# A change to a kernel

A Trainium2 kernel in Tile. Each change is traced through the code before it is run; then its result is given, and at the end why.

## The inputs

From the reference program:

~~~python
D_MODEL = 1024
BATCH = 1
SEQ = 256
DEPTH = 2
PLE_DIM = 256
N_ATTN_HEADS = 4
ATTN_HALF_DIM = 64
ATTN_V_DIM = 2 * ATTN_HALF_DIM
ATTN_WIDTH = N_ATTN_HEADS * 2 * ATTN_HALF_DIM
N_RWKV_HEADS = 8
RWKV_HEAD_DIM = 64
RWKV_WIDTH = N_RWKV_HEADS * RWKV_HEAD_DIM
DECAY_LORA = 64
AAA_LORA = 64
GATE_LORA = 128
RWKV_COLS = 3 * RWKV_WIDTH + DECAY_LORA + AAA_LORA + GATE_LORA
N_BRANCHES = 2
IN_COLS = 3 * ATTN_WIDTH + RWKV_COLS + N_BRANCHES * D_MODEL
D_FF = -(-8 * D_MODEL // (3 * 256)) * 256
NUM_BUCKETS = 32
MAX_DISTANCE = 128
Q_BLOCK = 128
NORM_EPS = 1e-6
SUBLN_EPS = 1e-5
GN_EPS = 64e-5
kernel_name = "hybrid_diffattn_rwkv7_gated_block"
_drawn_inputs = setup_inputs
def setup_inputs(seed: int = 0) -> dict:
    key = jax.random.key(seed)
    ks = iter(jax.random.split(key, 40))
    nrm = lambda shape, scale: jax.random.normal(next(ks), shape, jnp.float32) * scale
    gain = lambda shape: 1.0 + nrm(shape, 0.02)
    L, D = DEPTH, D_MODEL
    return {
        "x": nrm((BATCH, SEQ, D), 1.0),
        "p": nrm((DEPTH, BATCH, SEQ, PLE_DIM), 1.0),
        "rel_bias": nrm((NUM_BUCKETS, N_ATTN_HEADS, 2), 0.5),
        "norm_mix": gain((L, D)),
        "w_in": nrm((L, D, IN_COLS), D ** -0.5),
        "lam_q1": nrm((L, ATTN_HALF_DIM), 0.1),
        "lam_k1": nrm((L, ATTN_HALF_DIM), 0.1),
        "lam_q2": nrm((L, ATTN_HALF_DIM), 0.1),
        "lam_k2": nrm((L, ATTN_HALF_DIM), 0.1),
        "attn_subln": gain((L, ATTN_V_DIM)),
        "rwkv_mu": jax.random.uniform(next(ks), (L, RWKV_COLS), jnp.float32, 0.0, 1.0),
        "rwkv_w0": jax.random.uniform(next(ks), (L, RWKV_WIDTH), jnp.float32, -6.0, -1.0),
        "rwkv_w2": nrm((L, DECAY_LORA, RWKV_WIDTH), 0.1 * DECAY_LORA ** -0.5),
        "rwkv_a0": nrm((L, RWKV_WIDTH), 0.5),
        "rwkv_a2": nrm((L, AAA_LORA, RWKV_WIDTH), 0.5 * AAA_LORA ** -0.5),
        "rwkv_g2": nrm((L, GATE_LORA, RWKV_WIDTH), GATE_LORA ** -0.5),
        "rwkv_kk": 0.85 + nrm((L, RWKV_WIDTH), 0.05),
        "rwkv_ka": 1.0 + nrm((L, RWKV_WIDTH), 0.05),
        "rwkv_rk": nrm((L, N_RWKV_HEADS, RWKV_HEAD_DIM), 0.1),
        "rwkv_lnx_w": gain((L, RWKV_WIDTH)),
        "rwkv_lnx_b": nrm((L, RWKV_WIDTH), 0.02),
        "w_out_attn": nrm((L, ATTN_WIDTH, D), ATTN_WIDTH ** -0.5),
        "w_out_rwkv": nrm((L, RWKV_WIDTH, D), RWKV_WIDTH ** -0.5),
        "w_out": nrm((L, D, D), D ** -0.5),
        "norm_ffn": gain((L, D)),
        "w_ffn_gate": nrm((L, D, D_FF), D ** -0.5),
        "w_ffn_up": nrm((L, D, D_FF), D ** -0.5),
        "w_ffn_down": nrm((L, D_FF, D), D_FF ** -0.5),
        "norm_ple": gain((L, D)),
        "w_ple": nrm((L, PLE_DIM, D), PLE_DIM ** -0.5),
        "w_ple_gate": nrm((L, D, D), D ** -0.5),
        "norm_final": gain((D,)),
    }
def setup_inputs(seed=0):
    import zlib
    import numpy as np
    out = dict(_drawn_inputs(seed))
    spreads = {}
    factors = {'attn_subln': 5.231,
     'rwkv_w2': 8.0,
     'rwkv_kk': 3.964,
     'rwkv_ka': 2.772,
     'rwkv_lnx_w': 7.861,
     'rwkv_lnx_b': 6.96,
     'norm_ffn': 3.266,
     'norm_ple': 8.0,
     'norm_final': 2.887}
    for name, (base, spread) in spreads.items():
        noise = np.random.default_rng([zlib.crc32(name.encode()), seed]).standard_normal(out[name].shape)
        drawn = base * np.exp(spread * noise) if base else spread * noise
        out[name] = __import__('jax').numpy.asarray(drawn.astype(out[name].dtype))
    for name, factor in factors.items():
        out[name] = (out[name] * factor).astype(out[name].dtype)
    return out
~~~

## The kernel

This version passes the check below. Parts that the changes do not touch are left out, as marked.

~~~python
import math
from contextlib import ExitStack
import numpy as np
import concourse.bass as bass
import concourse.tile as tile
from concourse import mybir
from concourse._compat import with_exitstack
F32 = mybir.dt.float32
F32R = mybir.dt.float32r
I32 = mybir.dt.int32
AF = mybir.ActivationFunctionType
ALU = mybir.AluOpType
AX = mybir.AxisListType
P = 128
D = 1024
T = 256
L = 2
KT = D // P
DFF = 2816
NF = DFF // P
# ... lines 21 to 26 stand in the diff
K_ID, K_J, K_TRI, K_MG, K_M1, K_IND, K_BO, K_ONE, K_LT, K_GE, K_P0, K_P1, K_EYE = (
    0, 128, 256, 384, 512, 576, 578, 706, 834, 835, 836, 837, 838)
NCST = 838 + 256
def w_in_order():
    rw = [12 + i for i in (12, 13, 4, 5, 6, 7, 0, 1, 2, 3, 8, 9, 10, 11)]
    return rw, list(range(0, 8)), list(range(26, 42))
@with_exitstack
def trunk(ctx: ExitStack, tc: tile.TileContext, x_in, p_in, ws, par, lora, cst, fin, relb, onehot, out):
    nc = tc.nc
    V, A, G, PE = nc.vector, nc.scalar, nc.gpsimd, nc.tensor
    cp = ctx.enter_context(tc.tile_pool(name="cp", bufs=1))
    wp = ctx.enter_context(tc.tile_pool(name="wp", bufs=3))
    sp = ctx.enter_context(tc.tile_pool(name="sp", bufs=NSLOT))
    tp = ctx.enter_context(tc.tile_pool(name="tp", bufs=2))
# ... lines 41 to 43 left out
    def nm(s):
        uid[0] += 1
        return f"{s}_{uid[0]}"
    def slot(shape, dt=F32, s="s"):
        return sp.tile(shape, dt, tag="s", name=nm(s))
    def slot8(shape, dt=F32, s="s8"):
        return sp.tile(shape, dt, tag="s8", bufs=3, name=nm(s))
    def small(shape, dt=F32, tag="sm", bufs=8):
        return tp.tile(shape, dt, tag=tag, bufs=bufs, name=nm(tag))
    def psmm():
        return ps.tile([P, 512], F32, tag="mm", bufs=3, name=nm("mm"))
    def psax():
        return ps.tile([P, 512], F32, tag="ax", bufs=5, name=nm("ax"))
    nblk = ws.shape[2] // P
    class Stream:
        def __init__(self, l):
            self.l, self.pos, self.made = l, 0, []
        def make(self):
# ... lines 62 to 68 stand in the diff
            A.copy(wh[:, :n], raw[:, :n])
            V.tensor_sub(wl[:, :n], raw[:, :n], wh[:, :n].bitcast(F32))
            self.made.append((wh, wl))
        def take(self, n):
            c, o = divmod(self.pos, BPC)
            assert o + n <= BPC
            while len(self.made) <= min(c + LEAD, (nblk - 1) // BPC):
                self.make()
            wh, wl = self.made[c]
            self.pos += n
            return wh[:, o * P:(o + n) * P], wl[:, o * P:(o + n) * P]
    def three(dst, lh, ll, rh, rl, first, last):
# ... lines 81 to 95 stand in the diff
    tri = cs[:, K_TRI:K_TRI + P]
    ind2 = cs[:, K_IND:K_IND + 2]
    bones = cs[:, K_BO:K_BO + P]
    ones = cs[:, K_ONE:K_ONE + P]
    pr = cp.tile([P, L, NPAR], F32, name="pr")
    nc.sync.dma_start(out=pr, in_=par.rearrange("l p n -> p l n"))
    gf = cp.tile([P, KT], F32, name="gf")
    nc.sync.dma_start(out=gf, in_=fin)
    xs = cp.tile([P, KT, T], F32, name="xs")
    for i in range(4):
        nc.sync.dma_start(out=xs[:, 2 * i:2 * i + 2], in_=x_in[:, 2 * i:2 * i + 2])
    def rsqrt(x, n):
        i = small([P, n], I32)
        V.tensor_scalar(out=i, in0=x.bitcast(I32), scalar1=1, scalar2=None, op0=ALU.logical_shift_right)
        y = small([P, n], I32)
        V.tensor_scalar(out=y, in0=i, scalar1=-1.0, scalar2=1597463007.0, op0=ALU.mult, op1=ALU.add)
        y = y.bitcast(F32)
        for _ in range(3):
            t = small([P, n])
            V.tensor_mul(t, y, y)
            u = small([P, n])
            V.scalar_tensor_tensor(out=u, in0=t, scalar=-0.5, in1=x, op0=ALU.mult, op1=ALU.mult)
            y2 = small([P, n])
            V.scalar_tensor_tensor(out=y2, in0=u, scalar=1.5, in1=y, op0=ALU.add, op1=ALU.mult)
            y = y2
        return y
    def rms_head(g8):
        acc = None
        hs = []
        for k in range(KT):
# ... lines 126 to 133 left out
            sq = tp.tile([P, T], F32, tag="t1", bufs=3, name=nm("sq"))
# ... lines 135 to 137 left out
            else:
                a2 = tp.tile([P, T], F32, tag="acc", bufs=2, name=nm("acc"))
                V.tensor_add(a2, acc, sq)
                acc = a2
        pt = psax()
        for tb in range(2):
            PE.matmul(pt[:, tb:tb + 1], acc[:, tb * P:(tb + 1) * P], ones[:, 0:1], start=True, stop=True)
        ms = small([P, 2])
        V.tensor_scalar(out=ms, in0=pt[:, 0:2], scalar1=1.0 / D, scalar2=1e-6, op0=ALU.mult, op1=ALU.add)
        y = rsqrt(ms, 2)
        rs = small([P, 2], tag="rs", bufs=2)
        V.tensor_copy(rs, y)
        R = tp.tile([P, 2, P], F32, tag="R", bufs=1, name=nm("R"))
        V.tensor_copy(R, rs.unsqueeze(2).broadcast_to([P, 2, P]))
        pb = psax()
        for tb in range(2):
            PE.matmul(pb[:, tb * P:(tb + 1) * P], R[:, tb], ident, start=True, stop=True)
        bc = tp.tile([P, T], F32, tag="bc", bufs=2, name=nm("bc"))
        V.tensor_copy(bc, pb[:, 0:T])
        return hs, rs, bc
    def over2(bc):
        return bc.unsqueeze(1).broadcast_to([P, 2, T])
    def split(src, scale, hi, lo):
        A.activation(hi, src, AF.Copy, scale=scale)
        V.scalar_tensor_tensor(out=lo, in0=src, scalar=scale, in1=hi.bitcast(F32),
                               op0=ALU.mult, op1=ALU.subtract)
    bias = cp.tile([P, 8, T], F32, name="bias")
    def make_bias():
        rb = slot([33, 8], F32, "rb")
        oh = slot([33, 384], F32, "oh")
# ... lines 168 to 176 left out
        for i in range(4):
            rev = slot([P, 2, T], F32, "rev")
            src = bass.AP(va.tensor, va.offset + 2 * i * 384, [[1, P], [384, 2], [1, T]])
            nc.sync.dma_start(out=rev, in_=src)
            pj = psax()
            PE.matmul(pj, cs[:, K_J:K_J + P], rev, start=True, stop=True)
            A.copy(bias[:, 2 * i:2 * i + 2], pj)
    def layer(l):
        st = Stream(l)
        pl = pr[:, l]
        rw, at, gt = w_in_order()
        lam_init = 0.8 - 0.6 * math.exp(-0.3 * l)
        lo_sb = cp.tile([P, 3, 512], F32, name=nm("lora"), tag="lora")
        nc.sync.dma_start(out=lo_sb, in_=lora[l])
        w2x, a2, g2 = lo_sb[0:65, 0], lo_sb[64:128, 1], lo_sb[:, 2]
        omu = small([P, 14], tag="omu", bufs=1)
        V.tensor_scalar(out=omu, in0=pl[:, C_MU:C_MU + 14], scalar1=-1.0, scalar2=1.0, op0=ALU.mult, op1=ALU.add)
# ... lines 194 to 197 left out
        oka = small([P, 4], tag="oka", bufs=1)
        V.tensor_scalar(out=oka, in0=pl[:, C_KA:C_KA + 4], scalar1=-0.5, scalar2=1.0, op0=ALU.mult, op1=ALU.add)
        hs, rs, bc = rms_head(pl[:, C_NM:C_NM + KT])
        lp = small([P, 2], tag="lp", bufs=1)
        V.tensor_mul(lp, pl[:, C_LAM:C_LAM + 4:2], pl[:, C_LAM + 1:C_LAM + 4:2])
        plm = psax()
        PE.matmul(plm[:, 0:2], ones, lp, start=True, stop=True)
        le = small([P, 2], tag="le", bufs=1)
        A.activation(le, plm[:, 0:2], AF.Exp)
# ... lines 207 to 247 stand in the diff
            for jj in range(2):
                for tb in range(2):
# ... lines 250 to 257 stand in the diff
            pa = psax()
            for jj in range(2):
                j = 2 * jp + jj
                PE.matmul(pa[:, jj * T:(jj + 1) * T], a2[:, j * P:(j + 1) * P], zl[64:128, 0], start=True, stop=True)
                A.activation(th[:, j], pa[:, jj * T:(jj + 1) * T], AF.Tanh, scale=0.5, bias=ha0[:, j:j + 1])
        kk = slot([P, 4, T], F32, "kk")
        kq = slot([P, 4, T], F32, "kq")
        for j in range(4):
            A.activation(kk[:, j], zk[:, j], AF.Copy, scale=pl[:, C_KK + j:C_KK + j + 1])
            V.tensor_scalar(out=kq[:, j], in0=th[:, j], scalar1=hka[:, j:j + 1], scalar2=oka[:, j:j + 1],
# ... lines 268 to 273 stand in the diff
                o = (j * 2 + tb) * 2
                PE.matmul(pss[:, o:o + 2], sqk[:, j, tb * P:(tb + 1) * P], ind2, start=True, stop=True)
        km = small([P, 16], tag="km", bufs=1)
        V.tensor_scalar(out=km, in0=pss[:, 0:16], scalar1=1e-24, scalar2=None, op0=ALU.max)
# ... lines 278 to 283 stand in the diff
            for jj in range(2):
                for tb in range(2):
                    o = ((2 * jp + jj) * 2 + tb) * 2
                    PE.matmul(pb[:, (jj * 2 + tb) * P:(jj * 2 + tb + 1) * P], KR[:, o:o + 2].rearrange("p a b -> p (a b)"),
                              ident, start=True, stop=True)
            V.tensor_mul(kn[:, 2 * jp:2 * jp + 2], kk[:, 2 * jp:2 * jp + 2], pb.rearrange("p (j t) -> p j t", j=2))
        kp = slot([P, 4, T], F32, "kp")
        V.tensor_mul(kp, zk, kq)
        def cj(ap):
# ... lines 293 to 299 stand in the diff
        V.scalar_tensor_tensor(out=nb, in0=th, scalar=1.0, in1=kn, op0=ALU.add, op1=ALU.mult)
        nbp = slot([P, 4, T], F32, "nbp")
        V.scalar_tensor_tensor(out=nbp, in0=nb, scalar=-0.5, in1=Pi, op0=ALU.mult, op1=ALU.mult)
        for ch in range(2):
            cc = slice(2 * ch, 2 * ch + 2)
# ... lines 305 to 314 stand in the diff
        G.memset(AT[64:128, :, 0:64], 0.0)
        mg = cs[:, K_MG:K_MG + P]
        for q in range(4):
            ch, q8 = q // 2, 4 * (q % 2)
            for e in range(2):
                h, oh = half[e], half[1 - e]
                pg = psax()
                for i in range(4):
                    PE.matmul(pg[:, i * P:(i + 1) * P], NK[h, 4 * q + i].rearrange("p a s -> p (a s)"),
                              RA[e][ch][h, q8 + i], start=True, stop=True)
                pg3 = pg.rearrange("p (i s) -> p i s", i=4)
                V.tensor_mul(AT[h, 4 * q:4 * q + 4, e * 64:(e + 1) * 64], pg3[h, :, 0:64],
                             mg[h, 0:64].unsqueeze(1).broadcast_to([64, 4, 64]))
                V.tensor_mul(RB[h, 4 * q:4 * q + 4], pg3[h, :, 64:128],
# ... lines 329 to 334 stand in the diff
        for ch in range(2):
            for e in range(2):
                h, oh = half[e], half[1 - e]
                pv = psax()
                for i in range(8):
                    c, j = divmod(8 * ch + i, 4)
                    PE.matmul(pv[oh, i * 64:(i + 1) * 64], zv[h, j, c * 64:(c + 1) * 64], ident[h, h],
# ... lines 342 to 354 left out
        for j in range(4):
            A.activation(rkc[:, j], rk[:, j], AF.Copy, scale=pl[:, C_RK + j:C_RK + j + 1])
        for jp in range(2):
            pb = psax()
            for jj in range(2):
                PE.matmul(pb[:, jj * T:(jj + 1) * T], bones, rkc[:, 2 * jp + jj], start=True, stop=True)
            V.tensor_mul(bo[:, 2 * jp:2 * jp + 2], zv[:, 2 * jp:2 * jp + 2], pb.rearrange("p (j t) -> p j t", j=2))
        def quad(t, q):
            h, sh = divmod(q, 2)
# ... lines 364 to 376 stand in the diff
            pd = tp.tile([P, 15, 15], F32, tag="pd", bufs=1, name=nm("pd"))
            V.tensor_mul(pd[:, 0:t, 0:t], DD[:, 0:t, 0:t].rearrange("p s c -> p c s"),
                         X[:, t:t + 1, 0:t].broadcast_to([P, t, t]))
            V.tensor_reduce(out=DD[:, t, 0:t], in_=pd[:, 0:t, 0:t], axis=AX.X, op=ALU.add)
        Ds = slot([P, 16, 64], F32, "Ds")
        Dt = slot([P, 16, 64], F32, "Dt")
# ... lines 383 to 393 stand in the diff
            G.memset(t_[0:64, :, 64:128], 0.0)
            G.memset(t_[64:128, :, 0:64], 0.0)
        m1 = cs[:, K_M1:K_M1 + 64]
        for ch in range(2):
            p8 = slice(8 * ch, 8 * ch + 8)
            pq = psax()
            for i in range(8):
                PE.matmul(pq[:, i * 64:(i + 1) * 64], AT[:, 8 * ch + i], Ds[:, 8 * ch + i], start=True, stop=True)
            pq3 = pq.rearrange("p (i s) -> p i s", i=8)
# ... lines 403 to 408 stand in the diff
            pt3 = pt.rearrange("p (i s) -> p i s", i=8)
            for e in range(2):
                h = half[e]
                V.tensor_add(T3[h, p8, h], pt3[h], Dt[h, p8])
        for e in range(2):
            G.memset(SV[e][half[e], 0:4], 0.0)
        yb = slot([P, 4, T], F32, "yb")
        lt, ge = cs[:, K_LT:K_LT + 1], cs[:, K_GE:K_GE + 1]
        def four(pt):
            return pt[:, 0:256].rearrange("p (j v) -> p j v", j=4)
        for c in range(4):
            ch, c8 = c // 2, 4 * (c % 2)
            c4 = slice(4 * c, 4 * c + 4)
            pz = psax()
            for j in range(4):
# ... lines 424 to 445 stand in the diff
                    for e in range(2):
                        PE.matmul(four(pS)[half[e], j], NT[e][:, 4 * c + j], UV[e][:, 4 * c + j], start=True, stop=True)
                S1 = tp.tile([P, 4, 64], F32, tag="S1", bufs=1, name=nm("S1"))
                n4 = slice(4 * c + 4, 4 * c + 8)
# ... lines 450 to 456 stand in the diff
            for cc in (c - 1, c):
                for e in range(2):
                    h = half[e]
                    for j in range(4):
# ... lines 461 to 468 stand in the diff
                V.scalar_tensor_tensor(out=yc[:, :, e], in0=mu[:, :, e:e + 1].broadcast_to([P, 4, 64]), scalar=1.0 / 64,
                                       in1=four(py[e]), op0=ALU.mult, op1=ALU.add)
            A.square(ys, yc)
            va = small([P, 8], tag="va", bufs=1)
            V.tensor_reduce(out=va, in_=ys.rearrange("p j e v -> p (j e) v"), axis=AX.X, op=ALU.add)
            V.tensor_scalar(out=va, in0=va, scalar1=1.0 / 64, scalar2=64e-5, op0=ALU.mult, op1=ALU.add)
# ... lines 475 to 480 stand in the diff
            for j in range(4):
                A.activation(yb[:, j, ch * P:(ch + 1) * P], pt[:, j * P:(j + 1) * P], AF.Identity,
                             scale=pl[:, C_LW + j:C_LW + j + 1], bias=pl[:, C_LB + j:C_LB + j + 1])
        V.tensor_add(yb, yb, bo)
        yg = slot([P, 4, T], F32, "yg")
        for jp in range(2):
            pgate = psax()
            for jj in range(2):
                j = 2 * jp + jj
                PE.matmul(pgate[:, jj * T:(jj + 1) * T], g2[:, j * P:(j + 1) * P], sg, start=True, stop=True)
            V.tensor_mul(yg[:, 2 * jp:2 * jp + 2], yb[:, 2 * jp:2 * jp + 2], pgate.rearrange("p (j t) -> p j t", j=2))
# ... lines 492 to 588 stand in the diff
            mh = slot([P, 4, T], F32R, "mh")
            ml = slot([P, 4, T], F32R, "ml")
            split(ta[i], 0.5, mh, ml)
            ms += [(mh[:, k], ml[:, k]) for k in range(4)]
        def residual(src, nk):
            for b in range(4):
                pm = psmm()
                for i in range(2):
                    product(pm[:, i * T:(i + 1) * T], st, src, nk)
                V.tensor_add(xs[:, 2 * b:2 * b + 2], xs[:, 2 * b:2 * b + 2], pm.rearrange("p (a t) -> p a t", a=2))
        residual(ms, KT)
        hs, rs, bc = rms_head(pl[:, C_NF:C_NF + KT])
        fs = []
        for f in range(NF):
            if f % 4 == 0:
                fh = slot([P, 4, T], F32R, "fh")
                fl = slot([P, 4, T], F32R, "fl")
# ... lines 606 to 612 stand in the diff
            V.scalar_tensor_tensor(out=t_, in0=t_, scalar=1.0, in1=gu[:, 0], op0=ALU.add, op1=ALU.mult)
            V.scalar_tensor_tensor(out=t_, in0=t_, scalar=0.5, in1=gu[:, 1], op0=ALU.mult, op1=ALU.mult)
            split(t_, 1.0, fh[:, f % 4], fl[:, f % 4])
            fs.append((fh[:, f % 4], fl[:, f % 4]))
        residual(fs, NF)
        pi = slot([P, 2, T], F32, "pi")
        nc.sync.dma_start(out=pi, in_=p_in[l])
        ph = slot([P, 2, T], F32R, "ph")
        pl_ = slot([P, 2, T], F32R, "pl")
        split(pi, 1.0, ph, pl_)
        pes = [(ph[:, k], pl_[:, k]) for k in range(2)]
        eh = [slot([P, 4, T], F32, "eh") for _ in range(2)]
        for b in range(4):
            pm = psmm()
            for i in range(2):
                product(pm[:, i * T:(i + 1) * T], st, pes, 2)
            A.activation(eh[b // 2][:, 2 * (b % 2):2 * (b % 2) + 2], pm.rearrange("p (a t) -> p a t", a=2),
                         AF.Copy, scale=0.5)
        hs, rs, bc = rms_head(pl[:, C_NP:C_NP + KT])
        for b in range(4):
# ... lines 633 to 639 stand in the diff
                                   op0=ALU.add, op1=ALU.mult)
            V.tensor_add(xs[:, 2 * b:2 * b + 2], xs[:, 2 * b:2 * b + 2], gu)
        assert st.pos == nblk
    make_bias()
    for l in range(L):
# ... lines 645 to 651 stand in the diff
        nc.sync.dma_start(out=out[:, 2 * b:2 * b + 2], in_=o)
def _blocks(w, cols=P):
    K, N = w.shape
    return w.reshape(K // P, P, N // cols, cols).transpose(1, 2, 0, 3)
def _stream(inp, l):
    wi = _blocks(inp["w_in"][l])
# ... lines 658 to 665 left out
def _params(inp, l):
    half = lambda v: np.concatenate([v, np.zeros_like(v)])[:, None]
# ... lines 668 to 679 left out
def _consts():
# ... lines 681 to 686 left out
    s, t = (i % 64)[:, None], np.arange(64)[None]
    c[:, K_MG:K_MG + 64] = s < t
    c[:, K_MG + 64:K_MG + P] = s <= t
    c[:, K_M1:K_M1 + 64] = ((s // 16) % 2 == 1) & (t // 16 == s // 16 - 1)
    c[:, K_IND] = i < 64
    c[:, K_IND + 1] = i >= 64
    c[:, K_BO:K_BO + P] = same
    c[:, K_ONE:K_ONE + P] = 1.0
    c[:, K_LT] = (i % 64) < 32
    c[:, K_GE] = (i % 64) >= 32
    c[:, K_P0] = i % 2 == 0
    c[:, K_P1] = i % 2 == 1
    c[:, K_EYE:K_EYE + 256] = np.eye(16).reshape(1, 256)
    return c
def _onehot():
    d = 255 - np.arange(384)
    n = np.maximum(d, 0)
    nf = np.maximum(n, 16).astype(np.float32)
    large = 16 + (np.log(nf / np.float32(16)) / np.float32(math.log(128 / 16)) * np.float32(16)).astype(np.int32)
    b = np.where(n < 16, n, np.minimum(large, 31))
    b = np.where(d < 0, 32, b)
    o = np.zeros((33, 384), np.float32)
    o[b, np.arange(384)] = 1.0
    return o
def kernel(**inputs):
# ... lines 712 to 727 left out
    for k in arrays:
        arrays[k] = np.ascontiguousarray(arrays[k], dtype=np.float32)
        args.append(nc.dram_tensor(k, arrays[k].shape, F32, kind="ExternalInput").ap())
    args.append(nc.dram_tensor("out", (P, KT, T), F32, kind="ExternalOutput").ap())
# ... lines 732 to 736 left out
~~~

## The check

Each version is built for the chip and then run in the instruction-level simulator with its race detector on. The run must end, and the outputs must be finite and agree with the reference within bounds. A version can fail by a data race, a semaphore race, a deadlock, NaN or inf, wrong values, a read of memory that it has not written, or a refusal by the build. The simulator fills memory that was never written with NaN and refuses most reads of bytes that still belong to an earlier tile. Tile gives a tile its slot at its first write; tiles of one tag take their slots in the order in which the code first writes them, while other ready work may be reordered; a deadlock over slots is found when the kernel is built. The race detector takes semaphore waits and drains, with what follows from them, as order. Queue order serves between TensorE's matmuls and transposes, except in the row-tile case below; on another engine it does not order a compute instruction's write after an earlier compute instruction's read, whatever the distance. It also counts as data races, when nothing orders them, two engines on one PSUM bank and 32-partition quadrant, reads included; two matmuls from different row tiles of one tiling mode into one bank and quadrant; and two Pool instructions in which different Q7 cores both read or both write the same 16 partitions, the cores being counted from each operand's start partition. A wait on an engine's compute instruction covers its earlier compute instructions. Most reads of SBUF or PSUM bytes last written under another tensor's name are refused, padding included.

## Change 1, to the kernel above

~~~diff
--- before.py
+++ after.py
@@ -21,6 +21,7 @@
 BPC = 8
 NSLOT = 22
 LEAD = 2
+FILL = 1.5
 C_NM, C_NF, C_NP, C_MU, C_A0, C_KK, C_KA, C_LW, C_LB, C_RK, C_SL, C_LAM = (
     0, 8, 16, 24, 38, 42, 46, 50, 54, 58, 62, 63)
 NPAR = 67
@@ -62,7 +63,7 @@
             i = len(self.made)
             lo = i * BPC
             n = min(BPC, nblk - lo) * P
-            raw = wp.tile([P, BPC * P], F32, tag="raw", bufs=5, name=nm("raw"))
+            raw = wp.tile([P, BPC * P], F32, tag="raw", bufs=4, name=nm("raw"))
             nc.sync.dma_start(out=raw[:, :n], in_=ws[self.l, :, lo * P:lo * P + n])
             wh = wp.tile([P, BPC * P], F32R, tag="wh", bufs=3, name=nm("wh"))
             wl = wp.tile([P, BPC * P], F32R, tag="wl", bufs=3, name=nm("wl"))
@@ -81,15 +82,24 @@
         PE.matmul(dst, lh, rh, start=first, stop=False)
         PE.matmul(dst, lh, rl, start=False, stop=False)
         PE.matmul(dst, ll, rh, start=False, stop=last)
-    def product(dst, st, hs, nk):
+    def product_g(dst, st, hs, nk):
         k = 0
         while k < nk:
-            n = min(nk - k, BPC - st.pos % BPC)
+            n = min(nk - k, BPC - st.pos % BPC, 4)
             wh, wl = st.take(n)
             for i in range(n):
                 three(dst, wh[:, i * P:(i + 1) * P], wl[:, i * P:(i + 1) * P],
                       hs[k][0], hs[k][1], k == 0, k == nk - 1)
                 k += 1
+            yield 0.33 * n
+    def product(dst, st, hs, nk):
+        for _ in product_g(dst, st, hs, nk):
+            pass
+    def bank_g(st, src, nk):
+        pm = psmm()
+        for i in range(2):
+            yield from product_g(pm[:, i * T:(i + 1) * T], st, src, nk)
+        return pm.rearrange("p (a t) -> p a t", a=2)
     cs = cp.tile([P, NCST], F32, name="cs")
     nc.sync.dma_start(out=cs, in_=cst)
     ident = cs[:, K_ID:K_ID + P]
@@ -207,41 +217,170 @@
         lam = small([P, 1], tag="lam", bufs=1)
         V.scalar_tensor_tensor(out=lam, in0=le[:, 0:1], scalar=lam_init, in1=le[:, 1:2],
                                op0=ALU.add, op1=ALU.subtract)
+        half = [slice(0, 64), slice(64, 128)]
         zl = slot([P, 2, T], F32, "zl")
         zk = slot([P, 4, T], F32, "zk")
         zr = slot([P, 4, T], F32, "zr")
         zv = slot([P, 4, T], F32, "zv")
-        dest = [(zl, 0), (zk, 0), (zk, 2), (zr, 0), (zr, 2), (zv, 0), (zv, 2)]
-        for b in range(7):
-            pm = psmm()
-            for i in range(2):
-                product(pm[:, i * T:(i + 1) * T], st, hs, KT)
-            zp = tp.tile([P, 2, T + 1], F32, tag="g2", bufs=2, name=nm("zp"))
+        qk = [slot([P, 4, T], F32, "q"), slot([P, 4, T], F32, "k")]
+        vt = slot([P, 2, 512], F32, "vt")
+        oh_ = slot([P, 4, T], F32R, "oh")
+        ol_ = slot([P, 4, T], F32R, "ol")
+        ta = []
+        done = set()
+        def shift_bank(b):
+            pm = yield from bank_g(st, hs, KT)
+            zp = tp.tile([P, 2, T + 1], F32, tag="g2", bufs=3, name=nm("zp"))
             G.memset(zp[:, :, 0:1], 0.0)
-            V.tensor_mul(zp[:, :, 1:T + 1], pm.rearrange("p (a t) -> p a t", a=2), over2(bc))
+            V.tensor_mul(zp[:, :, 1:T + 1], pm, over2(bc))
             for i in range(2):
                 m = rw[2 * b + i] - 12
                 zb = tp.tile([P, T], F32, tag="t1", bufs=3, name=nm("zb"))
                 A.activation(zb, zp[:, i, 1:T + 1], AF.Copy, scale=omu[:, m:m + 1])
-                t_, o_ = dest[b]
+                t_, o_ = [(zl, 0), (zk, 0), (zk, 2), (zr, 0), (zr, 2), (zv, 0), (zv, 2)][b]
                 V.scalar_tensor_tensor(out=t_[:, o_ + i], in0=zp[:, i, 0:T],
                                        scalar=pl[:, C_MU + m:C_MU + m + 1], in1=zb,
                                        op0=ALU.mult, op1=ALU.add)
+            done.add(b)
+        def gate_bank(b):
+            if b % 2 == 0:
+                ta.append(slot([P, 4, T], F32, "ta"))
+            pm = yield from bank_g(st, hs, KT)
+            d_ = ta[b // 2][:, 2 * (b % 2):2 * (b % 2) + 2]
+            V.tensor_mul(d_, pm, over2(bc))
+            A.activation(d_, d_, AF.Tanh, scale=0.5)
+        oa = slot([P, 2, 4, P], F32, "oa")
+        osum = small([P, 2, 4], tag="os", bufs=1)
+        def scores(hd):
+            e_ = tp.tile([P, 2, 384], F32, tag="e", bufs=1, name=nm("e"))
+            for c in range(2):
+                hh = half[c]
+                pc = psax()
+                PE.matmul(pc[:, 0:256], qk[0][hh, hd, P:T], qk[1][hh, hd], start=True, stop=True)
+                PE.matmul(pc[:, 256:384], qk[0][hh, hd, 0:P], qk[1][hh, hd, 0:P], start=True, stop=True)
+                b_ = bias[:, 2 * hd + c]
+                V.tensor_add(e_[:, c, 0:256], pc[:, 0:256], b_)
+                V.tensor_add(e_[:, c, 256:384], pc[:, 256:384], b_[:, P:T])
+            mx = small([P, 2, 2])
+            V.tensor_reduce(out=mx[:, 0], in_=e_[:, :, 0:256], axis=AX.X, op=ALU.max, negate=True)
+            V.tensor_reduce(out=mx[:, 1], in_=e_[:, :, 256:384], axis=AX.X, op=ALU.max, negate=True)
+            sm = small([P, 2, 2])
+            for b, ks in ((0, slice(0, 256)), (1, slice(256, 384))):
+                for c in range(2):
+                    A.activation(e_[:, c, ks], e_[:, c, ks], AF.Exp, bias=mx[:, b, c:c + 1], accum_out=sm[:, b, c:c + 1])
+            rc = small([P, 2, 2])
+            V.reciprocal(rc, sm)
+            V.tensor_scalar_mul(rc[:, :, 1:2], rc[:, :, 1:2], lam)
+            W_ = tp.tile([P, 384], F32, tag="aW", bufs=1, name=nm("W"))
+            for b, ks in ((0, slice(0, 256)), (1, slice(256, 384))):
+                A.activation(e_[:, 1, ks], e_[:, 1, ks], AF.Copy, scale=rc[:, b, 1:2])
+                V.scalar_tensor_tensor(out=W_[:, ks], in0=e_[:, 0, ks], scalar=rc[:, b, 0:1], in1=e_[:, 1, ks],
+                                       op0=ALU.mult, op1=ALU.subtract)
+            return W_
+        def weighted(hd, W_):
+            pt = psax()
+            for i in range(3):
+                PE.transpose(pt[:, i * P:(i + 1) * P], W_[:, i * P:(i + 1) * P], ident)
+            WT = tp.tile([P, 384], F32, tag="WT", bufs=1, name=nm("WT"))
+            A.copy(WT, pt[:, 0:384])
+            yield 0.4
+            yield -1.0
+            pav = psax()
+            vh = slice(hd * P, (hd + 1) * P)
+            PE.matmul(pav[:, 0:P], WT[:, 256:384], vt[:, 0, vh], start=True, stop=True)
+            PE.matmul(pav[:, P:T], WT[:, 0:128], vt[:, 0, vh], start=True, stop=False)
+            PE.matmul(pav[:, P:T], WT[:, 128:256], vt[:, 1, vh], start=False, stop=True)
+            A.copy(oa[:, :, hd], pav[:, 0:T].rearrange("p (b v) -> p b v", b=2))
+            for tb in range(2):
+                junk = tp.tile([P, P], F32, tag="junk", bufs=1, name=nm("junk"))
+                A.activation(junk, pav[:, tb * P:(tb + 1) * P], AF.Square, accum_out=osum[:, tb, hd:hd + 1])
+        def attention_tail():
+            V.tensor_scalar(out=osum, in0=osum, scalar1=1.0 / P, scalar2=1e-5, op0=ALU.mult, op1=ALU.add)
+            orr = rsqrt(osum.rearrange("p a b -> p (a b)"), 8)
+            oa8 = oa.rearrange("p b h v -> p (b h) v")
+            V.tensor_mul(oa8, oa8, orr.unsqueeze(2).broadcast_to([P, 8, P]))
+            yield -3.0
+            sl = small([P, 1], tag="sl", bufs=1)
+            V.tensor_scalar_mul(sl, pl[:, C_SL:C_SL + 1], 1.0 - lam_init)
+            for tb in range(2):
+                pt = psax()
+                for hd in range(4):
+                    PE.transpose(pt[:, hd * P:(hd + 1) * P], oa[:, tb, hd], ident)
+                tk = slice(tb * P, (tb + 1) * P)
+                split(pt.rearrange("p (h t) -> p h t", h=4), sl, oh_[:, :, tk], ol_[:, :, tk])
+                yield 0.5
+        def branch_bank(g_, b, src):
+            pm = yield from bank_g(st, src, 4)
+            d_ = ta[g_ + b // 2][:, 2 * (b % 2):2 * (b % 2) + 2]
+            V.scalar_tensor_tensor(out=d_, in0=d_, scalar=1.0, in1=pm, op0=ALU.add, op1=ALU.mult)
+        def main_g():
+            for b in range(7):
+                yield from shift_bank(b)
+            for b in range(4):
+                pm = yield from bank_g(st, hs, KT)
+                V.scalar_tensor_tensor(out=qk[b // 2][:, 2 * (b % 2):2 * (b % 2) + 2], in0=pm,
+                                       scalar=0.125 if b < 2 else 1.0, in1=over2(bc), op0=ALU.mult, op1=ALU.mult)
+            pv2 = [psmm(), psmm()]
+            for k in range(KT):
+                wh, wl = st.take(4)
+                for tb in range(2):
+                    tk = slice(tb * P, (tb + 1) * P)
+                    PE.matmul(pv2[tb], hs[k][0][:, tk], wh, start=k == 0, stop=False)
+                    PE.matmul(pv2[tb], hs[k][1][:, tk], wh, start=False, stop=False)
+                    PE.matmul(pv2[tb], hs[k][0][:, tk], wl, start=False, stop=k == KT - 1)
+                yield 1.3
+            for tb in range(2):
+                A.activation(vt[:, tb], pv2[tb], AF.Copy, scale=rs[:, tb:tb + 1])
+            side = {}
+            for b in range(8):
+                if b < 4:
+                    side[b] = scores(b)
+                    yield 1.3
+                gb = gate_bank(b)
+                yield from gb
+                if b < 4:
+                    yield from weighted(b, side[b])
+                if b == 4:
+                    yield from attention_tail()
+            oas = [(oh_[:, k], ol_[:, k]) for k in range(4)]
+            for b in range(4):
+                yield from branch_bank(0, b, oas)
+        main = main_g()
+        state = {"end": False}
+        def advance():
+            try:
+                return next(main)
+            except StopIteration:
+                state["end"] = True
+                return 1e9
+        def need(b):
+            while b not in done:
+                advance()
+        credit = [0.0]
+        def fill(t):
+            credit[0] += t
+            while credit[0] > 0 and not state["end"]:
+                w_ = advance()
+                if w_ > 0:
+                    credit[0] -= w_
+        F_ = FILL
+        need(0)
         tw = slot([65, T], F32, "tw")
         G.memset(tw[64:65], 1.0)
         A.activation(tw[0:64], zl[0:64, 0], AF.Tanh)
-        sg = slot([P, T], F32, "sg")
+        sg = tp.tile([P, T], F32, tag="sg", bufs=1, name=nm("sg"))
         A.activation(sg, zl[:, 1], AF.Tanh, scale=0.5)
         V.tensor_scalar(out=sg, in0=sg, scalar1=0.5, scalar2=0.5, op0=ALU.mult, op1=ALU.add)
         ld = slot([P, 2, 512], F32, "ld")
+        need(1)
         for tb in range(2):
             pu = psax()
             PE.matmul(pu, tw[:, tb * P:(tb + 1) * P], w2x, start=True, stop=True)
             A.activation(ld[:, tb], pu, AF.Tanh, scale=0.5)
         ce = -0.5 * math.exp(-0.5)
         V.tensor_scalar(out=ld, in0=ld, scalar1=ce, scalar2=ce, op0=ALU.mult, op1=ALU.add)
-        Pp = tp.tile([P, 4, 4, 65], F32, tag="Pp", bufs=1, name=nm("Pp"))
-        G.memset(Pp[:, :, :, 0:1], 1.0)
+        need(2)
+        Pd = slot([P, 4, T], F32, "Pd")
         Pi = slot([P, 4, T], F32, "Pi")
         for jp in range(2):
             pc = psax()
@@ -250,8 +389,7 @@
                     j = 2 * jp + jj
                     PE.matmul(pc[:, jj * T + tb * P:jj * T + (tb + 1) * P],
                               ld[:, tb, j * P:(j + 1) * P], tri, start=True, stop=True)
-            A.activation(Pp[:, 2 * jp:2 * jp + 2, :, 1:65],
-                         pc.rearrange("p (j c t) -> p j c t", j=2, c=4), AF.Exp)
+            A.activation(Pd[:, 2 * jp:2 * jp + 2], pc.rearrange("p (j t) -> p j t", j=2), AF.Exp)
             A.activation(Pi[:, 2 * jp:2 * jp + 2], pc.rearrange("p (j t) -> p j t", j=2), AF.Exp, scale=-1.0)
         th = slot([P, 4, T], F32, "th")
         for jp in range(2):
@@ -268,6 +406,7 @@
                             op0=ALU.mult, op1=ALU.add)
         sqk = slot([P, 4, T], F32, "sqk")
         A.square(sqk, kk)
+        need(3)
         pss = psax()
         for j in range(4):
             for tb in range(2):
@@ -278,6 +417,7 @@
         ky = rsqrt(km, 16)
         KR = slot([P, 16, 64], F32, "KR")
         V.tensor_copy(KR, ky.unsqueeze(2).broadcast_to([P, 16, 64]))
+        need(4)
         kn = slot([P, 4, T], F32, "kn")
         for jp in range(2):
             pb = psax()
@@ -293,7 +433,6 @@
             return ap.rearrange("p j (c t) -> p j c t", c=4)
         RA = [[slot([P, 8, P], F32, "RA") for _ in range(2)] for _ in range(2)]
         NK = slot8([P, 16, 2, 64], F32, "NK")
-        half = [slice(0, 64), slice(64, 128)]
         def pj(t8):
             return t8.rearrange("p (c j) n -> p j c n", j=4)
         nb = slot([P, 4, T], F32, "nb")
@@ -305,10 +444,15 @@
             p8 = slice(8 * ch, 8 * ch + 8)
             for e in range(2):
                 h = half[e]
-                V.tensor_mul(pj(RA[e][ch][h, :, 0:64]), cj(kn)[h, :, cc], Pp[h, :, cc, 0:64])
+                ra = pj(RA[e][ch][h, :, 0:64])
+                G.tensor_copy(ra[:, :, :, 0:1], cj(kn)[h, :, cc, 0:1])
+                V.tensor_mul(ra[:, :, :, 1:64], cj(kn)[h, :, cc, 1:64], cj(Pd)[h, :, cc, 0:63])
                 A.copy(pj(NK[h, p8, e]), cj(nbp)[h, :, cc])
                 V.tensor_mul(pj(NK[h, p8, 1 - e]), cj(kp)[h, :, cc], cj(Pi)[h, :, cc])
-                V.tensor_mul(pj(RA[e][ch][h, :, 64:128]), cj(zr)[h, :, cc], Pp[h, :, cc, 1:65])
+                V.tensor_mul(pj(RA[e][ch][h, :, 64:128]), cj(zr)[h, :, cc], cj(Pd)[h, :, cc])
+        need(6)
+        PC = small([P, 4, 4], tag="PC", bufs=1)
+        G.tensor_copy(PC.unsqueeze(3), cj(Pd)[:, :, :, 63:64])
         AT = slot8([P, 16, P], F32, "AT")
         RB = slot([P, 16, 64], F32, "RB")
         G.memset(AT[0:64, :, 64:128], 0.0)
@@ -329,6 +473,7 @@
                              mg[h, 64:128].unsqueeze(1).broadcast_to([64, 4, 64]))
                 V.tensor_mul(RA[e][ch][oh, q8:q8 + 4], pg3[oh],
                              mg[oh].unsqueeze(1).broadcast_to([64, 4, P]))
+                fill(0.5 * F_)
         SV = [slot([P, 16, 64], F32, "SV") for _ in range(2)]
         UV = [slot([P, 16, 64], F32, "UV") for _ in range(2)]
         NT = [slot([P, 16, 64], F32, "NT") for _ in range(2)]
@@ -364,13 +509,13 @@
             o = sh * 32 if t.shape[2] == 64 else h * 64 + sh * 32
             return t[32 * q:32 * q + 32, :, o:o + 32].rearrange("q p (b j) -> q j p b", b=2)
         p0, p1 = cs[:, K_P0:K_P0 + 1], cs[:, K_P1:K_P1 + 1]
-        dti = slot([P, 16, 32], F32, "dti")
+        dti = tp.tile([P, 16, 32], F32, tag="g2", bufs=3, name=nm("dti"))
         for q in range(4):
             V.transpose(dti[32 * q:32 * q + 32], quad(AT, q))
-        X = slot([P, 16, 16], F32, "X")
+        X = tp.tile([P, 16, 16], F32, tag="X", bufs=1, name=nm("X"))
         V.tensor_scalar_mul(X, dti[:, :, 0:16], p0)
         V.scalar_tensor_tensor(out=X, in0=dti[:, :, 16:32], scalar=p1, in1=X, op0=ALU.mult, op1=ALU.add)
-        DD = slot([P, 16, 16], F32, "DD")
+        DD = tp.tile([P, 16, 16], F32, tag="DD", bufs=1, name=nm("DD"))
         V.tensor_copy(DD, cs[:, K_EYE:K_EYE + 256].rearrange("p (a b) -> p a b", a=16))
         V.tensor_copy(DD[:, 1, 0:1], X[:, 1, 0:1])
         for t in range(2, 16):
@@ -383,11 +528,12 @@
         G.memset(Ds, 0.0)
         G.memset(Dt, 0.0)
         for tile_, src in ((Dt, DD), (Ds, DD.rearrange("p t s -> p s t"))):
-            ex = slot([P, 16, 32], F32, "ex")
+            ex = tp.tile([P, 16, 32], F32, tag="g2", bufs=3, name=nm("ex"))
             V.tensor_scalar_mul(ex[:, :, 0:16], src, p0)
             V.tensor_scalar_mul(ex[:, :, 16:32], src, p1)
             for q in range(4):
                 V.transpose(quad(tile_, q), ex[32 * q:32 * q + 32])
+        fill(18 * F_)
         Q1 = slot8([P, 16, P], F32, "Q1")
         T3 = slot8([P, 16, P], F32, "T3")
         for t_ in (Q1, T3):
@@ -403,6 +549,7 @@
             for e in range(2):
                 h = half[e]
                 V.tensor_mul(Q1[h, p8, h], pq3[h], m1[h].unsqueeze(1).broadcast_to([64, 8, 64]))
+            fill(1.4 * F_)
             pt = psax()
             for i in range(8):
                 PE.matmul(pt[:, i * 64:(i + 1) * 64], Q1[:, 8 * ch + i], Dt[:, 8 * ch + i], start=True, stop=True)
@@ -424,22 +571,26 @@
                 for e in range(2):
                     PE.matmul(four(pz)[half[e], j], RA[e][ch][:, c8 + j, 0:64], SV[e][:, 4 * c + j], start=True, stop=True)
             Z = tp.tile([P, 4, 64], F32, tag="Z", bufs=2, name=nm("Z"))
-            V.tensor_copy(Z, four(pz))
+            A.copy(Z, four(pz))
+            fill(0.8 * F_)
             pw = psax()
             for j in range(4):
                 PE.matmul(four(pw)[:, j], T3[:, 4 * c + j], Z[:, j], start=True, stop=True)
             W = tp.tile([P, 4, 64], F32, tag="W", bufs=1, name=nm("W"))
             A.activation(W, four(pw), AF.Copy, scale=lt)
+            fill(0.8 * F_)
             pw2 = psax()
             for j in range(4):
                 PE.matmul(four(pw2)[:, j], AT[:, 4 * c + j], W[:, j], start=True, stop=True)
             Z2 = tp.tile([P, 4, 64], F32, tag="Z2", bufs=1, name=nm("Z2"))
             V.scalar_tensor_tensor(out=Z2, in0=four(pw2), scalar=ge, in1=Z, op0=ALU.mult, op1=ALU.add)
+            fill(0.8 * F_)
             pu = psax()
             for j in range(4):
                 PE.matmul(four(pu)[:, j], T3[:, 4 * c + j], Z2[:, j], start=True, stop=True)
-            for e in range(2):
-                V.tensor_copy(UV[e][half[e], c4], four(pu)[half[e]])
+            V.tensor_copy(UV[0][half[0], c4], four(pu)[half[0]])
+            A.copy(UV[1][half[1], c4], four(pu)[half[1]])
+            fill(0.8 * F_)
             if c < 3:
                 pS = psax()
                 for j in range(4):
@@ -450,7 +601,8 @@
                 for e in range(2):
                     h = half[e]
                     V.tensor_add(S1[h], four(pS)[h], SV[e][h, c4])
-                    V.tensor_mul(SV[e][h, n4], S1[h], Pp[h, :, c, 64:65].broadcast_to([64, 4, 64]))
+                    V.tensor_mul(SV[e][h, n4], S1[h], PC[h, :, c:c + 1].broadcast_to([64, 4, 64]))
+                fill(1.6 * F_)
             if c % 2 == 0:
                 continue
             py = [psax(), psax()]
@@ -461,8 +613,8 @@
                         dst = four(py[e])[half[cc % 2], j]
                         PE.matmul(dst, RA[e][ch][:, 4 * (cc % 2) + j, 64:128], SV[e][:, 4 * cc + j], start=True, stop=False)
                         PE.matmul(dst, RB[h, 4 * cc + j], UV[e][h, 4 * cc + j], start=False, stop=True)
-            yc = slot([P, 4, 2, 64], F32, "yc")
-            ys = slot([P, 4, 2, 64], F32, "ys")
+            yc = tp.tile([P, 4, 2, 64], F32, tag="g2", bufs=3, name=nm("yc"))
+            ys = tp.tile([P, 4, 2, 64], F32, tag="g2", bufs=3, name=nm("ys"))
             mu = small([P, 4, 2], tag="mu", bufs=1)
             for e in range(2):
                 V.tensor_reduce(out=mu[:, :, e], in_=four(py[e]), axis=AX.X, op=ALU.add, negate=True)
@@ -475,6 +627,7 @@
             yr = rsqrt(va, 8)
             V.tensor_mul(yc.rearrange("p j e v -> p (j e) v"), yc.rearrange("p j e v -> p (j e) v"),
                          yr.unsqueeze(2).broadcast_to([P, 8, 64]))
+            fill(6 * F_)
             pt = psax()
             for j in range(4):
                 PE.transpose(pt[:, j * P:(j + 1) * P], yc[:, j].rearrange("p e v -> p (e v)"), ident)
@@ -492,97 +645,11 @@
         yh = slot([P, 4, T], F32R, "yh")
         yl = slot([P, 4, T], F32R, "yl")
         split(yg, 1.0, yh, yl)
-        qk = [slot([P, 4, T], F32, "q"), slot([P, 4, T], F32, "k")]
+        fill(1e6)
+        yrs = [(yh[:, k], yl[:, k]) for k in range(4)]
         for b in range(4):
-            pm = psmm()
-            for i in range(2):
-                product(pm[:, i * T:(i + 1) * T], st, hs, KT)
-            V.scalar_tensor_tensor(out=qk[b // 2][:, 2 * (b % 2):2 * (b % 2) + 2], in0=pm.rearrange("p (a t) -> p a t", a=2),
-                                   scalar=0.125 if b < 2 else 1.0, in1=over2(bc), op0=ALU.mult, op1=ALU.mult)
-        vt = slot([P, 2, 512], F32, "vt")
-        pv2 = [psmm(), psmm()]
-        for k in range(KT):
-            wh, wl = st.take(4)
-            for tb in range(2):
-                tk = slice(tb * P, (tb + 1) * P)
-                PE.matmul(pv2[tb], hs[k][0][:, tk], wh, start=k == 0, stop=False)
-                PE.matmul(pv2[tb], hs[k][1][:, tk], wh, start=False, stop=False)
-                PE.matmul(pv2[tb], hs[k][0][:, tk], wl, start=False, stop=k == KT - 1)
-        for tb in range(2):
-            A.activation(vt[:, tb], pv2[tb], AF.Copy, scale=rs[:, tb:tb + 1])
-        oa = slot([P, 2, 4, P], F32, "oa")
-        osum = small([P, 2, 4], tag="os", bufs=1)
-        for hd in range(4):
-            e_ = slot([P, 2, 384], F32, "e")
-            for c in range(2):
-                hh = half[c]
-                pc = psax()
-                PE.matmul(pc[:, 0:256], qk[0][hh, hd, P:T], qk[1][hh, hd], start=True, stop=True)
-                PE.matmul(pc[:, 256:384], qk[0][hh, hd, 0:P], qk[1][hh, hd, 0:P], start=True, stop=True)
-                b_ = bias[:, 2 * hd + c]
-                V.tensor_add(e_[:, c, 0:256], pc[:, 0:256], b_)
-                V.tensor_add(e_[:, c, 256:384], pc[:, 256:384], b_[:, P:T])
-            mx = small([P, 2, 2])
-            V.tensor_reduce(out=mx[:, 0], in_=e_[:, :, 0:256], axis=AX.X, op=ALU.max, negate=True)
-            V.tensor_reduce(out=mx[:, 1], in_=e_[:, :, 256:384], axis=AX.X, op=ALU.max, negate=True)
-            sm = small([P, 2, 2])
-            for b, ks in ((0, slice(0, 256)), (1, slice(256, 384))):
-                for c in range(2):
-                    A.activation(e_[:, c, ks], e_[:, c, ks], AF.Exp, bias=mx[:, b, c:c + 1], accum_out=sm[:, b, c:c + 1])
-            rc = small([P, 2, 2])
-            V.reciprocal(rc, sm)
-            V.tensor_scalar_mul(rc[:, :, 1:2], rc[:, :, 1:2], lam)
-            W_ = slot([P, 384], F32, "W")
-            for b, ks in ((0, slice(0, 256)), (1, slice(256, 384))):
-                V.tensor_scalar_mul(e_[:, 1, ks], e_[:, 1, ks], rc[:, b, 1:2])
-                V.scalar_tensor_tensor(out=W_[:, ks], in0=e_[:, 0, ks], scalar=rc[:, b, 0:1], in1=e_[:, 1, ks],
-                                       op0=ALU.mult, op1=ALU.subtract)
-            pt = psax()
-            for i in range(3):
-                PE.transpose(pt[:, i * P:(i + 1) * P], W_[:, i * P:(i + 1) * P], ident)
-            WT = slot([P, 384], F32, "WT")
-            A.copy(WT, pt[:, 0:384])
-            pav = psax()
-            vh = slice(hd * P, (hd + 1) * P)
-            PE.matmul(pav[:, 0:P], WT[:, 256:384], vt[:, 0, vh], start=True, stop=True)
-            PE.matmul(pav[:, P:T], WT[:, 0:128], vt[:, 0, vh], start=True, stop=False)
-            PE.matmul(pav[:, P:T], WT[:, 128:256], vt[:, 1, vh], start=False, stop=True)
-            V.tensor_copy(oa[:, :, hd], pav[:, 0:T].rearrange("p (b v) -> p b v", b=2))
-            for tb in range(2):
-                junk = tp.tile([P, P], F32, tag="junk", bufs=1, name=nm("junk"))
-                A.activation(junk, pav[:, tb * P:(tb + 1) * P], AF.Square, accum_out=osum[:, tb, hd:hd + 1])
-        V.tensor_scalar(out=osum, in0=osum, scalar1=1.0 / P, scalar2=1e-5, op0=ALU.mult, op1=ALU.add)
-        orr = rsqrt(osum.rearrange("p a b -> p (a b)"), 8)
-        oa8 = oa.rearrange("p b h v -> p (b h) v")
-        V.tensor_mul(oa8, oa8, orr.unsqueeze(2).broadcast_to([P, 8, P]))
-        sl = small([P, 1], tag="sl", bufs=1)
-        V.tensor_scalar_mul(sl, pl[:, C_SL:C_SL + 1], 1.0 - lam_init)
-        oh_ = slot([P, 4, T], F32R, "oh")
-        ol_ = slot([P, 4, T], F32R, "ol")
-        for tb in range(2):
-            pt = psax()
-            for hd in range(4):
-                PE.transpose(pt[:, hd * P:(hd + 1) * P], oa[:, tb, hd], ident)
-            tk = slice(tb * P, (tb + 1) * P)
-            split(pt.rearrange("p (h t) -> p h t", h=4), sl, oh_[:, :, tk], ol_[:, :, tk])
-        ta = [slot([P, 4, T], F32, "ta") for _ in range(4)]
-        for b in range(8):
-            pm = psmm()
-            for i in range(2):
-                product(pm[:, i * T:(i + 1) * T], st, hs, KT)
-            d_ = ta[b // 2][:, 2 * (b % 2):2 * (b % 2) + 2]
-            V.tensor_mul(d_, pm.rearrange("p (a t) -> p a t", a=2), over2(bc))
-            A.activation(d_, d_, AF.Tanh, scale=0.5)
-        oas = [(oh_[:, k], ol_[:, k]) for k in range(4)]
-        yrs = [(yh[:, k], yl[:, k]) for k in range(4)]
-        for g_, src in ((0, oas), (2, yrs)):
-            for b in range(4):
-                pm = psmm()
-                for i in range(2):
-                    product(pm[:, i * T:(i + 1) * T], st, src, 4)
-                d_ = ta[g_ + b // 2][:, 2 * (b % 2):2 * (b % 2) + 2]
-                V.scalar_tensor_tensor(out=d_, in0=d_, scalar=1.0, in1=pm.rearrange("p (a t) -> p a t", a=2),
-                                       op0=ALU.add, op1=ALU.mult)
+            for _ in branch_bank(2, b, yrs):
+                pass
         ms = []
         for i in range(2):
             V.tensor_add(ta[i], ta[i], ta[2 + i])
@@ -606,7 +673,7 @@
             pm = psmm()
             for i in range(2):
                 product(pm[:, i * T:(i + 1) * T], st, hs, KT)
-            gu = tp.tile([P, 2, T], F32, tag="g2", bufs=2, name=nm("gu"))
+            gu = tp.tile([P, 2, T], F32, tag="g2", bufs=3, name=nm("gu"))
             V.tensor_mul(gu, pm.rearrange("p (a t) -> p a t", a=2), over2(bc))
             t_ = tp.tile([P, T], F32, tag="t1", bufs=3, name=nm("ft"))
             A.activation(t_, gu[:, 0], AF.Tanh, scale=0.5)
@@ -633,7 +700,7 @@
             pm = psmm()
             for i in range(2):
                 product(pm[:, i * T:(i + 1) * T], st, hs, KT)
-            gu = tp.tile([P, 2, T], F32, tag="g2", bufs=2, name=nm("gu"))
+            gu = tp.tile([P, 2, T], F32, tag="g2", bufs=3, name=nm("gu"))
             V.tensor_mul(gu, pm.rearrange("p (a t) -> p a t", a=2), over2(bc))
             A.activation(gu, gu, AF.Tanh, scale=0.5)
             V.scalar_tensor_tensor(out=gu, in0=gu, scalar=1.0, in1=eh[b // 2][:, 2 * (b % 2):2 * (b % 2) + 2],
@@ -645,7 +712,7 @@
         layer(l)
     _, rs, bc = rms_head(None)
     for b in range(4):
-        o = tp.tile([P, 2, T], F32, tag="g2", bufs=2, name=nm("o"))
+        o = tp.tile([P, 2, T], F32, tag="g2", bufs=3, name=nm("o"))
         for i in range(2):
             k = 2 * b + i
             V.scalar_tensor_tensor(out=o[:, i], in0=xs[:, k], scalar=gf[:, k:k + 1], in1=bc, op0=ALU.mult, op1=ALU.mult)
~~~

### Trace

1. Hunks in order.
   - `FILL = 1.5` is new.
   - `raw` goes from 5 to 4 buffers.
   - `product` becomes the generator `product_g` with at most 4 blocks per step; `bank_g` holds one `mm` bank.
   - Shift banks, q/k/v, scores, gates, attention tail and the first output branch move into `main_g`, driven by `need` and `fill`.
   - `sg`, `X`, `DD`, `e`, `aW`, `WT` become separate `tp` tags. `dti`, `ex`, `yc`, `ys` join `g2`, which goes to 3 buffers.
   - `Pp` (65 columns) becomes slot `Pd` plus small `PC`, with two new Pool copies.
   - `Z` and half of `UV` are copied on ScalarE.
   - The old attention block is removed, `fill(1e6)` added.

2. Stream order. Old order: 7 shift banks, 4 q/k banks, v, 8 gates, branch with `oas`, branch with `yrs`. `main_g` takes the same sequence, and `branch_bank(2, b, yrs)` follows `fill(1e6)`. Pieces of 4 divide `BPC = 8`, and before v the position is 112 + 64 = 176, a multiple of 8, so `take(4)` keeps `o + n <= BPC`. `made` still runs two groups ahead over 3 `wh` buffers. The writer of group c+2 needs group c-1, whose readers came earlier. No cycle there.

3. Are z tiles written before use? `need(0)` precedes `tw` and `sg` (bank 0 fills `zl`); `need(2)` precedes `kk` (banks 1, 2 fill `zk`); `need(4)` precedes the `RA` products with `zr`; `need(6)` precedes the `zv` transposes. Each `done.add(b)` comes after both halves are written. The generators close over `hs`, `rs`, `bc`; the rebind by the FFN `rms_head` follows `fill(1e6)`, by which time `main` has ended.

4. Values of the decay. Old `Pp[...,0]` was 1, so column 0 of `ra` is `kn` itself, which `G.tensor_copy(ra[:, :, :, 0:1], ...)` gives. Columns 1..63 use `Pd` 0..62, matching old `Pp` 1..63. The `zr` part uses all 64 columns, matching `Pp[1:65]`. `PC` takes column 63, matching `Pp[..., 64:65]`. Shapes are [64,4,2,1] on both sides and [128,4,4,1] for `PC`. All operands are SBUF, so Pool may run these. The two halves of `kn` are read by Pool on disjoint partitions, and no other Pool reader of `Pd` appears.

5. PSUM. `pm` stays open over yields in an `mm` bank, while the recurrent code uses `ax`. `pv2` holds two of three `mm` banks, and no other `mm` user runs between its yields. In `weighted` the yields come after `A.copy(WT, ...)`, so no `ax` bank is held there. Every `fill` in the scan follows the read of its preceding `ax` bank. `pu` is read by VectorE on partitions 0 to 63 and ScalarE on 64 to 127, different quadrants. The second half's `start` in `pm` clears bits of a completed group only.

6. Slots of tag `s`, 22. Counting `hs` as 4 slots (its lines are left out), one full-width bank costs 4 × 1.32 = 5.28. After `need(6)` q bank 0 has one step done. Eight `fill(0.75)` give 6.0, five steps, so q is written. At `fill(27)` credit is about 26.4: ten q/k steps (13.2), eight v steps (10.4), `scores(0)` 1.3, two gate steps. Live: hs 4, RA 4, RB 1, SV/UV/NT 6, `bo` 1, q/k 2, `vt` 1, Ds/Dt 2, which is 21.

7. Next, the two `fill(2.1)` in the Q1 loop. The second, at ch 1, writes `ta[0]`, yields 0.4, and goes on through -1.0 with credit about 0.02, so `oa` is also written. Ds had its last read in the `pq` matmuls just before. Live: 19 without Ds and Dt, Dt 1, `ta[0]` 1, `oa` 1. That needs correcting: the base without Ds/Dt is 4+4+1+6+1+2+1 = 19, so the total is 22. It fits exactly. Later `ta[1]` arrives with Dt dead, again 22. By the first `yb` write, about 22.1 of credit has carried `main` into gate 4, so q, k and `vt` are dead and there is room. No slot cycle shows.

8. Other tags. `W_` with one buffer is consumed by `weighted(b)` before `scores(b + 1)`. `e` is dead after `scores`. `yc` spans `fill(9)`, but no `g2` user remains in `main` once shift banks are done. `sm` values are never held over a yield.

9. Space. Is the change in `tp` paid for? Removed: one `raw` 4096 and `Pp` 4·4·65·4 = 4160, together 8256. Added, padded to 32 bytes: third `g2` buffer 2080, `sg` 1024, `X` 1024, `DD` 1024, `e` 3072, `aW` 1536, `WT` 1536, `PC` 64, together 11360. Growth is 3104 bytes per partition. `NSLOT` stays 22, so the moved tiles return nothing.

10. Total in bytes.
    - `cp`: `cs` 1094·4 = 4376, `pr` 536 (544 padded), `gf` 32, `xs` 8192, `bias` 8192, `lora` 6144: about 27480.
    - `wp`: 4·4096 + 6·4096 = 40960.
    - `sp`: 22·4096 + 3·8192 = 114688.
    - `tp`: `t1` 3072, `acc` 2048, `R` 1024, `bc` 2048, `g2` 6240, `e` 3072, `aW` and `WT` 3072, `junk` 512, `sg`/`X`/`DD` 3072, `pd` about 928, `Z` 2048, `W`/`Z2`/`S1` 3072: 30208. Small tags: `sm` 512, the rest about 576, so about 1088.

    Sum: 27480 + 40960 + 114688 + 31296 = 214424.

11. Limit. The Trainium skill's SBUF page gives 224 KiB active less 16 KiB of descriptor scratch, about 208 KiB, or 212992 bytes. The new total is over by about 1.4 KB. The old total is 214424 - 3104 = 211320, which fits with about 1.7 KB free and agrees with the passing version. Even without any small tag the new sum is 213336, still over. Left-out lines can only add tags. The one soft spot is that the page calls the figure approximate.

12. Weighing. Order, values, PSUM use and slots all close, with the slot count at exactly 22 in two places. The pool reservation exceeds the stated usable bytes on every schedule, and it is met before any instruction runs. The forecast is a refusal for lack of SBUF space. A pass would rest on a somewhat larger true limit, with the `oa` write at 22 live slots as the riskiest access, closed by Ds having its last read in `pq`.

Verdict before the run: the build refuses it (chance of passing: 27 in 100).

### Result

The version was refused by the build.

~~~text
ValueError: Not enough space for pool "tp" with 30.5625 kb per partition, max_allocated=0 in MemoryType.SB. There was 29 kb per partition left
  Pool allocated at kernel.py:41
  line 800, in kernel: trunk(tc, *args)
~~~

## Trying a fix

Steps 9 to 11 found this fault. The message's 30.5625 kb for pool "tp" is step 10's 30208 + 1088 = 31296 bytes, and its 29 kb left is 29696 bytes. A repair has to free 1600 bytes; `X` and `DD` can use the two `acc` buffers, idle outside `rms_head`.

~~~diff
--- before.py
+++ after.py
@@ -513,8 +513,8 @@
         for q in range(4):
             V.transpose(dti[32 * q:32 * q + 32], quad(AT, q))
-        X = tp.tile([P, 16, 16], F32, tag="X", bufs=1, name=nm("X"))
+        X = tp.tile([P, 16, 16], F32, tag="acc", bufs=2, name=nm("X"))
         V.tensor_scalar_mul(X, dti[:, :, 0:16], p0)
         V.scalar_tensor_tensor(out=X, in0=dti[:, :, 16:32], scalar=p1, in1=X, op0=ALU.mult, op1=ALU.add)
-        DD = tp.tile([P, 16, 16], F32, tag="DD", bufs=1, name=nm("DD"))
+        DD = tp.tile([P, 16, 16], F32, tag="acc", bufs=2, name=nm("DD"))
         V.tensor_copy(DD, cs[:, K_EYE:K_EYE + 256].rearrange("p (a b) -> p a b", a=16))
         V.tensor_copy(DD[:, 1, 0:1], X[:, 1, 0:1])
~~~

Both tiles hold 1024 bytes per partition, as `acc` does, so `tp` falls by 2048 to 29248 bytes, 448 under the room left. The last `acc` is read before `X` is written, and the next `rms_head` follows the last read of `DD`, so no slot cycle arises. The refusal may have hidden other faults: the slot count touches 22, and the new Pool copies count cores from partition 64 in one case and 0 in another. Chance of passing: 60 in 100.

The patched version passed the check.

The pass confirms that the build now places `tp` and that no slot deadlock, race or wrong value shows in the check; the patched version was not run on a chip. The patch cures the fault. It keeps the whole change and gives up only the separate buffers of `X` and `DD`, which now wait for `acc` tiles. That `acc` idles outside `rms_head` was read from printed lines only. Folding `W_` and `WT` into `e_` would free 3072 bytes, untested.

## Why change 1 failed

Every SBUF pool reserves its full size per partition when the kernel is built, and it has to fit in what the SBUF pools still open before it leave; the build's refusal shows this for `tp`. The passing kernel was protected by a margin of 1504 bytes: its `tp` took 24096 with 25600 left. The growth of 3104 bytes exceeded that margin, and `NSLOT` at 22 gave none of it back.

On a chip. The build refuses this version, so no program exists and nothing reaches a chip.

The trace in hindsight. Steps 9 to 11 decided it, and the steps' growth and `tp` sum hold on a recount. The small-tag part of step 10 rested partly on left-out lines, and the message bears it out. Step 11 doubted the limit because the page calls it approximate: its total was over the page's figure by 1432 bytes, while the build was short by 1600. The slot counts of step 6 (21) and step 7 (22) rested on four `hs` slots in left-out lines; the patched version leaves the `sp` slots as they were, and it builds without a deadlock.

To carry over. When a change adds tags or buffers, add up every pool in bytes with padding against the SBUF limit. Tiles moved out of a slot tag into tags of their own return nothing unless that tag's count or its largest tile shrinks.
